# A change to a kernel

A Trainium2 kernel in raw Bass. Each change is traced through the code before it is run; then its result is given, and at the end why.

## The inputs

From the reference program:

~~~python
D_MODEL = 1024
BATCH = 1
SEQ = 256
DEPTH = 2
CHUNK = 64
EPS = 1e-6
N_A = DEPTH // 2
N_B = DEPTH - N_A
A_CHUNK = 128
A_DFF = 2 * D_MODEL
A_GROUPS = 8
A_GROUP_DIM = A_DFF // A_GROUPS
B_HEADS = 16
B_HEAD_DIM = D_MODEL // B_HEADS
N_LEFT_CHUNKS = 8
BAND = (N_LEFT_CHUNKS + 1) * CHUNK
MAX_REL = 256
ATTN_SCALE = B_HEAD_DIM ** -0.5
NEG_INF = -1e30
FFN_HIDDEN = -(-8 * D_MODEL // (3 * 256)) * 256
DEPTH_2 = 1
MEM_LEN = 256
HEAD_DIM = 64
NSA_HEADS = 8
NSA_KV_HEADS = 2
NSA_GROUP = NSA_HEADS // NSA_KV_HEADS
SB_HEADS = 8
MIX_WIDTH = (NSA_HEADS + SB_HEADS) * HEAD_DIM
CMP_LEN = 32
CMP_STRIDE = 16
CMP_HIDDEN = 256
SEL_BLOCK = 64
SEL_TOPK = 16
WINDOW = 512
Q_BLOCK = 128
ROT_DIM = HEAD_DIM // 4
ROPE_THETA = 500000.0
MEM_HEADS = 4
D_FF = 2816
NORM_EPS = 1e-6
NEG = -1e30
FORCE_SCORE = 1e4
KV_W = NSA_KV_HEADS * HEAD_DIM
IN_COLS = sum(IN_SPLITS)
_drawn_inputs = setup_inputs
def setup_inputs(seed=0):
    out = dict(first_inputs(seed))
    for name, value in second_inputs(seed + 1).items():
        if name != "x":
            out[name + "_2"] = value
    return out
def setup_inputs(seed=0):
    import zlib
    import numpy as np
    out = dict(_drawn_inputs(seed))
    spreads = {}
    factors = {'a_sgu_norm': 5.47,
     'kv_norm': 8.0,
     'b_norm': 8.0,
     'b_rel_bias': 5.303,
     'ffn_norm': 2.988,
     'nsa_q_norm_2': 8.0,
     'nsa_kc_norm_2': 8.0,
     'nsa_ks_norm_2': 8.0,
     'nsa_kw_norm_2': 8.0,
     'cmp_pos_k_2': 8.0,
     'cmp_pos_v_2': 3.128,
     'mem_x_norm_2': 8.0,
     'mem_kv_norm_2': 8.0,
     'mem_q_norm_2': 8.0,
     'mem_k_norm_2': 8.0,
     'ffn2_norm_2': 3.257}
    for name, (base, spread) in spreads.items():
        noise = np.random.default_rng([zlib.crc32(name.encode()), seed]).standard_normal(out[name].shape)
        drawn = base * np.exp(spread * noise) if base else spread * noise
        out[name] = __import__('jax').numpy.asarray(drawn.astype(out[name].dtype))
    for name, factor in factors.items():
        out[name] = (out[name] * factor).astype(out[name].dtype)
    return out
~~~

## The kernel

This version passes the check below. Parts that the changes do not touch are left out, as marked.

~~~python
from contextlib import ExitStack
import numpy as np
import concourse.bass as bass
from concourse import mybir
P = 128
F32 = mybir.dt.float32
F32R = mybir.dt.float32r
I32 = mybir.dt.int32
ALU = mybir.AluOpType
ACT = mybir.ActivationFunctionType
AX_X = mybir.AxisListType.X
TOK = 256
TT = TOK // P
D = 1024
KD = D // P
HEAD = 64
# ... lines 17 to 25 left out
B_HEADS = 16
# ... lines 27 to 36 left out
BLK = 512
# ... lines 38 to 57 left out
def build(nc, ins, out):
# ... lines 59 to 138 left out
    def banks(k):
        n_at[0] += k
        return n_at[0] - k
    def splits(k):
        m_at[0] += k
        return banks(k), m_at[0] - k
# ... lines 145 to 154 left out
        return dict(norm=tr, c=c, tr=t, cd=blocks(2), mem=between)
# ... lines 156 to 162 left out
    def banks_list(n):
        return list(range(banks(n), n_at[0]))
    def freed(n):
        before = len([x for x in ACT_FREED if x < n])
        return (s_afree, before + 1) if n in ACT_FREED else (s_tfree, n + 1 - before)
# ... lines 168 to 176 left out
    N_MIX = banks(16)
    M_MIX = m_at[0]
    m_at[0] += 8
    C_WOUT = blocks(2)
    F = [ffn_numbers()]
    T_KV = tile_splits()
    T_Q = tile_splits()
# ... lines 184 to 203 stand in the diff
    F.append(ffn_numbers())
    T_MIX2 = tile_splits()
    C_MIN = blocks(4)
    N_CSEL = banks(1)
    N_SB = [banks(4)]
    N_HEADS = banks(3)
    N_SB.append(banks(4))
    ACT_FREED = [n + h for n in N_SB for h in range(4)]
    C_MKV = blocks(1)
    STEPS2 = [(0, 0, (0, 1, 2, 3)), (0, 1, (0, 1, 2, 3))] + [(1, w, js) for w in range(2) for js in ((0, 1), (2, 3))]
    K_SW = 12
    N_S2, N_P2, T_ON = [], [], []
    N_S2.append(banks(2))
    N_S2.append(banks(2))
    N_P2.append(banks(2))
    N_CHT = banks(1)
    N_S2.append(banks(2))
    N_P2.append(banks(2))
    N_CKV = banks(2)
    N_S2.append(banks(2))
    N_P2.append(banks(2))
# ... lines 225 to 227 left out
    N_P2.append(banks(2))
    N_CP = banks(1)
    N_S2.append(banks(2))
    N_P2.append(banks(2))
    N_CO = banks(2)
    T_ON.append(splits(1))
    N_P2.append(banks(2))
    N_MKT = banks(1)
    T_ON.append(splits(1))
    C_MO = blocks(2)
    K_MATT = 24
    T_MX, N_MQT, N_S3, N_P3, T_MEMO = [splits(2), splits(2)], [], [], [], []
    N_MQT.append(banks(1))
    N_S3.append(banks(2))
    N_P3.append(banks(2))
    N_MQT.append(banks(1))
    N_S3.append(banks(2))
    T_MEMO.append(splits(1))
    N_P3.append(banks(2))
    T_FFN3 = [splits(2)]
    T_MEMO.append(splits(1))
# ... lines 249 to 255 stand in the diff
        def sem(name):
            return ctx.enter_context(nc.semaphore(name))
        acc = [ctx.enter_context(nc.psum_tensor(f"acc{i}", [P, BLK], F32)) for i in range(4)]
        tb = [ctx.enter_context(nc.psum_tensor(f"turn{i}", [P, BLK], F32)) for i in range(4)]
        raw = sb("raw", [P, RAW, UNIT])
# ... lines 261 to 274 left out
        xn = sb("xn", [P, TT, D])
# ... lines 276 to 279 left out
        after = sb("after", [P, P])
# ... lines 281 to 301 left out
        with ExitStack() as s:
# ... lines 303 to 305 left out
            val = sb("val", [P, TT, D], where=s)
            sc1 = sb("sc1", [P, 2, 2, BLK], where=s)
            pt1 = sb("pt1", [P, 2, BLK], where=s)
            mx1 = sb("mx1", [P, 12, 4], where=s)
            nm1 = sb("nm1", [P, 12, 4], where=s)
            sum1 = sb("sum1", [P, TT, B_HEADS], where=s)
            rs1 = sb("rs1", [P, TT, B_HEADS], where=s)
# ... lines 313 to 347 left out
                cmp_hl = [sb(f"cmp_{x}", [P, 2, 16, 32], F32R, where=s2) for x in ("high", "low")]
# ... lines 349 to 386 left out
        s_turned = sem("bank_filled")
        s_thi = sem("turned_high")
        s_tfree = sem("bank_read")
# ... lines 390 to 393 left out
        s_vstat = sem("v_squares")
        s_spr = sem("spatial_scaled")
        s_prod = sem("mixed_ready")
        s_max = sem("score_max")
        s_exp = sem("exp_done")
# ... lines 399 to 404 stand in the diff
        s_mixl = sem("mixer_loads")
        s_meml = sem("memory_loaded")
        s_ang = sem("angles_reduced")
        s_trig = sem("trig_done")
# ... lines 409 to 420 left out
        s_afree = sem("stick_weights")
# ... lines 422 to 441 left out
        def xt_rows(buf, hl, t, q):
            return xt[buf][:, hl, 4 * q:4 * q + 4, t * P:(t + 1) * P]
# ... lines 444 to 448 left out
        def spread(ap, dims):
            return bass.AP(ap.tensor, ap.offset, [list(ap.ap[0])] + dims)
# ... lines 451 to 483 left out
        def _(pool):
            chain = [0]
            def link(i):
                chain[0] += 1
                i.then_inc(s_pch, 1)
                pool.wait_ge(s_pch, chain[0])
# ... lines 490 to 514 left out
            def rsqrt_of(dst, src, n, width, ready, value, done):
                pool.wait_ge(ready, value)
# ... lines 517 to 565 left out
            pool.wait_ge(s_read, F[0]["cd"] + 2)
            table = ins["b_rel_bias"]
            pool.dma_start(rel[:], bass.AP(table.tensor, 2 * TOK + 1 - 384, [[1, P], [2 * TOK + 1, B_HEADS], [1, TOK]])
                           ).then_inc(s_stage, 16)
            pool.wait_ge(s_stage, 16)
# ... lines 571 to 579 stand in the diff
            row_rsqrts(2)
            load_gain(G_FINAL)
            load_gain(G_FFN2)
            row_rsqrts(4)
            load_gain(G_MIX)
# ... lines 585 to 587 left out
            for i, v in enumerate(THETA ** (-np.arange(0, ROT, 2, dtype=np.float32) / np.float32(ROT))):
                link(nc.gpsimd.memset(freq[:, i:i + 1], float(np.float32(v))))
            link(nc.gpsimd.memset(posi[:], 0))
            for i, name in enumerate(("nsa_q_norm_2", "nsa_ks_norm_2", "nsa_kw_norm_2", "nsa_kc_norm_2")):
                pool.dma_start(gain12[:, i, :], across(ins[name], HEAD)).then_inc(s_mixl, 16)
            for i, x in enumerate("kv"):
# ... lines 594 to 607 left out
        def _(act):
            done = [0]
            def split_to(n):
                for u in range(done[0], min(n, N_UNITS)):
# ... lines 612 to 615 left out
                    nc.scalar.activation(w_hi[:, u % RING, 0:kt * w], raw[:, u % RAW, 0:kt * w],
                                         ACT.Copy).then_inc(s_hi, 1)
                done[0] = max(done[0], n)
            def squares(r, t, src, ready, value, plain=None):
                act.wait_ge(ready, value)
# ... lines 621 to 625 left out
            def high(n, dst):
                act.wait_ge(s_turned, n + 1)
                src = tb[n % 4][:]
                if len(dst.shape) == 3:
                    src = src.rearrange("p (k n) -> p k n", k=dst.shape[1])
                nc.scalar.activation(dst, src, ACT.Copy).then_inc(s_thi, 1)
# ... lines 632 to 643 left out
            def ffn(f):
                u0, c0, tr = U_FFN[f][0], F[f]["c"], F[f]["tr"]
                for b in range(FFN_NB):
# ... lines 647 to 649 left out
                    if b == 0:
                        act.wait_ge(s_rstd, RSQRTS.index((R_FFN[f], 1)) + 1)
# ... lines 652 to 665 left out
            def high_half(u, i):
                half = slice(i * UNIT // 2, (i + 1) * UNIT // 2)
                nc.scalar.activation(w_hi[:, u, half], raw[:, u % RAW, half], ACT.Copy).then_inc((s_phi, s_hi)[i], 1)
# ... lines 669 to 701 left out
            norm_stage(R_FFN0, 0, C_WOUT, F[0]["norm"], U_WOUT + 8)
            ffn(0)
            norm_stage(R_KV, 1, F[0]["cd"], T_KV, U_V)
            def read_values(b):
                act.wait_ge(s_used, U_V + 2 * b + 2)
                for t in range(TT):
                    last = nc.scalar.activation(val[:, t, b * BLK:(b + 1) * BLK], acc[2 * ((C_V + b) % 2) + t][:],
                                                ACT.Copy)
                last.then_inc(s_read, 1)
            def read_kq(i):
                act.wait_ge(s_used, U_KQ + i + 1)
                dst = (kt_, qt)[i % 2][:, 2 * (i // 2):2 * (i // 2) + 2, :].rearrange("p k n -> p (k n)")
                nc.scalar.activation(dst, acc[2 - 2 * (i % 2)][:], ACT.Copy).then_inc(s_kq, 1)
            def exps(i):
                g, t, js = STEPS1[i]
                nk = keys_of(t)
                for half in range(2):
                    act.wait_ge(s_max, 2 * i + half + 1)
                    for e, j in enumerate(js):
                        seg = sc1[:, i % 2, half, e * nk:(e + 1) * nk]
# ... lines 722 to 729 stand in the diff
                high_rows(T_Q, 1, t)
            split_to(U_KQ + 2)
            read_values(1)
            split_to(U_KQ + 4)
            read_kq(0)
# ... lines 735 to 739 left out
            split_to(U_KQ + 7)
            read_kq(3)
            split_to(U_KQ + 8)
            exps(1)
            read_kq(4)
# ... lines 745 to 753 stand in the diff
            read_kq(7)
# ... lines 755 to 760 stand in the diff
            high_rows(F[1]["norm"], 0, 0)
            split_to(U_O + 6)
            squares(R_FFN1, 0, X, s_row, 3, squares_out[:])
            split_to(U_O + 8)
            high_rows(F[1]["norm"], 0, 1)
# ... lines 766 to 772 left out
            high_rows(F[2]["norm"], 0, 0)
# ... lines 774 to 776 left out
            high_rows(F[2]["norm"], 0, 1)
# ... lines 778 to 785 left out
            def read_sqk(b, i):
                act.wait_ge(s_used, U_SQK[b] + i + 1)
                dst = (sqt, skt)[i][:, 2 * b:2 * b + 2, :].rearrange("p k n -> p (k n)")
                nc.scalar.activation(dst, acc[2 * i][:], ACT.Copy).then_inc(s_kq, 1)
            def stick_logs(b):
                if b:
                    act.wait_ge(s_sbpv, b)
                for h in range(4):
                    n = N_SB[b] + h
                    act.wait_ge(s_turned, n + 1)
                    nc.scalar.activation(stick[:, h, :], tb[n % 4][:, 0:384], ACT.Softplus, scale=SCALE).then_inc(s_sp, 1)
            def stick_weights(b):
                for h in range(4):
                    act.wait_ge(s_tri, 4 * b + h + 1)
                    nc.scalar.activation(stick[:, h, :], tb[(N_SB[b] + h) % 4][:, 0:384], ACT.Exp,
                                         scale=SCALE).then_inc(s_afree, 1)
            def stick_high(b):
                act.wait_ge(s_used, U_SQK[1] + 2)
                act.wait_ge(s_sbpv, b + 1)
                nc.scalar.activation(pair(xt_hl(0), 0, 4 + 2 * b), acc[(3, 1)[b]][:], ACT.Copy).then_inc(s_sbhi, 1)
            def exps2(i):
                t, w, js = STEPS2[i]
                nk = keys_of(t)
                for g in range(2):
# ... lines 810 to 815 left out
                    last.then_inc(s_afree, 1)
            def exps3(t):
                for half in range(2):
# ... lines 819 to 825 left out
                    last.then_inc(s_afree, 1)
            def high_memo(t):
                n = T_MEMO[t][0]
                act.wait_ge(s_turned, n + 1)
                nc.scalar.activation(xt[0][:, 0, 0:2, t * P:(t + 1) * P],
                                     tb[n % 4][:, 0:256].rearrange("p (k n) -> p k n", k=2), ACT.Copy).then_inc(s_thi, 1)
            split_to(U_MIN + 6)
            act.wait_ge(s_built, 3)
            nc.scalar.activation(ident_r[:], ident[:], ACT.Copy).then_inc(s_masks, 1)
            nc.scalar.activation(unseen_r[:], unseen[:], ACT.Copy).then_inc(s_masks, 1)
            nc.scalar.activation(ahead_r[:], ahead[:], ACT.Copy).then_inc(s_masks, 1)
# ... lines 837 to 850 left out
            nc.scalar.activation(cmp_hl[0][:], cmp_g, ACT.Copy).then_inc(s_chi, 1)
# ... lines 852 to 910 left out
        def _(dve):
# ... lines 912 to 914 left out
            def link(i):
                chain[0] += 1
                i.then_inc(s_dch, 1)
                dve.wait_ge(s_dch, chain[0])
            def split_to(n):
                for u in range(done[0], min(n, N_UNITS)):
                    kt, w, _ = units[u]
                    dve.wait_ge(s_hi, u + 1)
                    V.tensor_tensor(w_lo[:, u % RING, 0:kt * w], raw[:, u % RAW, 0:kt * w],
                                    w_hi[:, u % RING, 0:kt * w].bitcast(F32), ALU.subtract).then_inc(s_lo, 1)
                done[0] = max(done[0], n)
            def low(n, m, dst, hi):
                dve.wait_ge(s_thi, m + 1)
                src = tb[n % 4][:]
                if len(dst.shape) == 3:
                    src = src.rearrange("p (k n) -> p k n", k=dst.shape[1])
                V.tensor_tensor(dst, src, hi.bitcast(F32), ALU.subtract).then_inc(s_tfree, 1)
# ... lines 932 to 936 left out
            def scaled(src, r, g, t, dst=None, done=None):
                dve.wait_ge(s_rstd, RSQRTS.index((r, t)) + 1)
# ... lines 939 to 942 left out
            def gained(g, t, ready, value):
                dve.wait_ge(ready, value)
                dve.wait_ge(s_gain[g % 2], 16 * (g // 2 + g % 2))
                V.tensor_tensor(xn[:, t, :], X[:, t, :], gain_rows[:, g % 2, :], ALU.mult).then_inc(s_xn, 1)
# ... lines 947 to 1000 left out
            def copy_bank(n, dst, cols=BLK):
                dve.wait_ge(s_turned, n + 1)
                V.tensor_copy(dst, tb[n % 4][:, 0:cols]).then_inc(s_tfree, 1)
            def first_gained(t):
                dve.wait_ge(s_x[t], 16)
                for i in range(2):
                    dve.wait_ge(s_gainp, i + 1)
                    half = slice(i * BLK, (i + 1) * BLK)
                    V.tensor_tensor(xn[:, t, half], X[:, t, half], acc[2 * i + 1][:], ALU.mult).then_inc((s_xh, s_xn)[i], 1)
# ... lines 1010 to 1024 left out
            def mix_steps(b):
                for pos in MIX_AT.get(b, ()):
                    what, gp, i = MIX_ORDER[pos]
                    n = N_MIX + pos
                    if what == "mix":
                        dve.wait_ge(s_turned, n + 1)
                        V.tensor_tensor(mixed[:], tb[n % 4][:], sgu_gain[:, gp * BLK:(gp + 1) * BLK],
                                        ALU.mult).then_inc(s_tfree, 1)
                        dve.wait_ge(s_tfree, n + 1)
# ... lines 1034 to 1060 left out
            norm_stage(0, C_WOUT, U_WOUT + 7, None, R_FFN0, G_FFN0, F[0]["norm"])
# ... lines 1062 to 1065 left out
            def rel_bias(t, half, js, nk):
                first = rel[:, 2 * js[0] + half, 0:nk]
                return bass.AP(first.tensor, first.offset + nk - 1, [list(first.ap[0]), [2 * TOK, len(js)], [-1, nk]])
            def shift(i):
                g, t, js = STEPS1[i]
                nk, nh = keys_of(t), len(js)
                for half in range(2):
                    n = N_S1[i] + half
                    dve.wait_ge(s_turned, n + 1)
# ... lines 1075 to 1081 stand in the diff
            def shares(i):
                for half in range(2):
# ... lines 1084 to 1099 stand in the diff
            split_to(U_KQ + 6)
            dve.wait_ge(s_rel, 1)
            shift(0)
            shares(0)
# ... lines 1104 to 1113 stand in the diff
            low_out(1, 0)
            shares(3)
            split_to(U_O + 3)
            low_out(0, 0)
# ... lines 1118 to 1125 stand in the diff
            low_out(0, 1)
            residual(2, C_O, U_O + 3, 0)
            gained(G_FFN1, 0, s_row, 3)
            split_to(U_O + 5)
            low_rows(F[1]["norm"], 0, 0)
# ... lines 1131 to 1134 left out
            low_rows(F[1]["norm"], 0, 1)
# ... lines 1136 to 1141 left out
            low_rows(F[2]["norm"], 0, 0)
# ... lines 1143 to 1188 left out
            dve.wait_ge(*freed(N_CSEL))
            for i in range(2):
                for g in range(2):
                    V.tensor_tensor(cmp_g[:, i, :, 16 * g:16 * g + N_CMP],
                                    spread(cmp_a[:, i, g, :], [[1, 16], [8, N_CMP]]),
                                    spread(pe_t[:, i, :], [[1, 16], [0, N_CMP]]), ALU.add).then_inc(s_cg, 1)
# ... lines 1195 to 1212 left out
            V.tensor_tensor(cmp_hl[1][:], cmp_g, cmp_hl[0][:].bitcast(F32), ALU.subtract).then_inc(s_clo, 1)
# ... lines 1214 to 1229 left out
            def stick_low(b):
                dve.wait_ge(s_sbhi, b + 1)
                V.tensor_tensor(pair(xt_hl(0), 1, 4 + 2 * b), acc[(3, 1)[b]][:], pair(xt_hl(0), 0, 4 + 2 * b).bitcast(F32),
                                ALU.subtract).then_inc(s_sbo, 1)
            split_to(U_MIN + 15)
            for i in range(2):
                dve.wait_ge(s_turned, N_HEADS + i + 1)
                dst = z[:, :, 2 * i * P:2 * (i + 1) * P].rearrange("p t (j n) -> p j t n", j=2)
                V.tensor_copy(dst, tb[(N_HEADS + i) % 4][:].rearrange("p (j t n) -> p j t n", j=2, t=2)
                              ).then_inc(s_tfree, 1)
# ... lines 1240 to 1243 left out
            def turned_hidden():
                dve.wait_ge(s_turned, N_CHT + 1)
# ... lines 1246 to 1252 left out
                last.then_inc(s_tfree, 1)
# ... lines 1254 to 1259 left out
            def compressed_heads():
                n = N_CKV
                dve.wait_ge(s_turned, n + 1)
                V.tensor_copy(kcn[:, 2, :], tb[n % 4][0:32, 0:HEAD]).then_inc(s_tfree, 1)
                dve.wait_ge(*freed(n))
                link(V.tensor_tensor(kcn[:, 0, :], kcn[:, 2, :], kcn[:, 2, :], ALU.mult))
                V.tensor_reduce(hss[0:32, 24:25], kcn[:, 0, :], AX_X, ALU.add).then_inc(s_hsq, 1)
                dve.wait_ge(s_turned, n + 2)
                V.tensor_tensor(vbd[:], spread(tb[(n + 1) % 4][:], [[0, 8], [1, HEAD]]),
                                spread(heads_of[:], [[1, 8], [0, HEAD]]), ALU.mult).then_inc(s_tfree, 1)
# ... lines 1270 to 1276 left out
            def compressed_scores():
                for g in range(2):
                    n = N_CS + g
                    dve.wait_ge(s_turned, n + 1)
                    V.tensor_tensor(shares[:, :, g],
                                    tb[n % 4][:, 0:P].rearrange("p (t j n) -> p t j n", t=2, j=4),
                                    spread(cmp_add[:], [[16, 2], [0, 4], [1, 16]]), ALU.add).then_inc(s_tfree, 1)
                dve.wait_ge(*freed(N_CS + 1))
                link(V.tensor_reduce(cmx[:], rows, AX_X, ALU.max))
                V.tensor_tensor(rows, rows, spread(cmx[:], [[1, 16], [0, 16]]), ALU.subtract).then_inc(s_cmx, 1)
            def compressed_shares():
                dve.wait_ge(s_cexp, 1)
                for g in range(2):
                    p4 = shares[:, :, g]
                    V.tensor_tensor(p4, p4, spread(cmp_keep[:], [[16, 2], [0, 4], [1, 16]]), ALU.mult).then_inc(s_cp, 1)
# ... lines 1292 to 1299 left out
            def compressed_out():
                for t in range(TT):
                    n = N_CO + t
                    dve.wait_ge(s_turned, n + 1)
                    V.tensor_tensor(heads3(on[:, t, :]), heads3(tb[n % 4][:]), per_head(wgt[:, 0, t, :]), ALU.mult
                                    ).then_inc(s_tfree, 1)
            def largest(n, nh, mx, nm):
                dve.wait_ge(s_turned, n + 1)
# ... lines 1308 to 1313 left out
            def shares2(i):
                for g in range(2):
                    if i:
                        dve.wait_ge(s_pv, K_SW + 2 * i - 1 + g)
                    copy_bank(N_P2[i] + g, pt2[:, g, :])
            def part_out(w, t):
# ... lines 1320 to 1322 left out
                dve.wait_ge(s_pv, K_SW + 2 * last_step + 2)
                V.tensor_tensor(heads3(xn[:, t, w * BLK:(w + 1) * BLK]), heads3(acc[1 + 2 * w][:]),
                                per_head(wgt[:, w + 1, t, :]), ALU.mult).then_inc(s_swr, 1)
            def sum_out(t):
                dve.wait_ge(*freed(N_CO + t))
                dve.wait_ge(s_swr, 2 * t + 2)
                link(V.tensor_tensor(on[:, t, :], on[:, t, :], xn[:, t, 0:BLK], ALU.add))
                V.tensor_tensor(on[:, t, :], on[:, t, :], xn[:, t, BLK:D], ALU.add).then_inc(s_o, 1)
            def low_on(t):
                low(T_ON[t][0], T_ON[t][1], xt_rows(0, 1, t, 0), xt_rows(0, 0, t, 0))
            def memory_keys():
# ... lines 1334 to 1339 left out
                V.tensor_tensor(heads, heads, spread(mrs[:, 8:16], [[4, TT], [1, 4], [0, HEAD]]), ALU.mult).then_inc(s_mq, 1)
# ... lines 1341 to 1346 left out
            def query_squares(t):
# ... lines 1348 to 1351 left out
                dve.wait_ge(s_rstd, RSQRTS.index((R_MEMX, t)) + 1)
                V.scalar_tensor_tensor(sums, sums, rx, spread(rx, [[0, 4]]), ALU.mult, ALU.mult).then_inc(s_hsq, 1)
# ... lines 1354 to 1358 left out
            def turned_queries(t):
                n = N_MQT[t]
                dve.wait_ge(s_turned, n + 1)
                V.tensor_copy(mqt[:, 0:2, t * P:(t + 1) * P], tb[n % 4][:, 0:256].rearrange("p (k n) -> p k n", k=2)
                              ).then_inc(s_tfree, 1)
            def shift3(t):
                for half in range(2):
                    n = N_S3[t] + half
                    mx = mx3[:, 2 * t + half, 0:2]
                    dve.wait_ge(s_turned, n + 1)
# ... lines 1369 to 1376 left out
            def memory_out(t):
                link(V.reciprocal(rs3[:, t, :], sum3[:, t, :]))
                dve.wait_ge(s_pv, K_MATT + 2 * t + 2)
                V.tensor_tensor(xn[:, t, 0:256].rearrange("p (h d) -> p h d", d=HEAD),
                                acc[2 + t][:, 0:256].rearrange("p (h d) -> p h d", d=HEAD),
                                spread(rs3[:, t, :], [[1, 4], [0, HEAD]]), ALU.mult).then_inc(s_o, 1)
            def low_memo(t):
# ... lines 1384 to 1386 left out
                V.tensor_tensor(lo, tb[n % 4][:, 0:256].rearrange("p (k n) -> p k n", k=2), hi.bitcast(F32),
                                ALU.subtract).then_inc(s_tfree, 1)
# ... lines 1389 to 1455 left out
        def _(pe):
            mm = nc.tensor.matmul
            def take(n):
                if n >= 4:
                    pe.wait_ge(*freed(n - 4))
                return tb[n % 4]
            def turn(n, sources, before=None):
                b = take(n)
                for i, src in enumerate(sources):
                    last = nc.tensor.transpose(b[:, i * P:(i + 1) * P], src, ident[:])
                    if i == 0 and before:
                        last.then_inc(before, 1)
                last.then_inc(s_turned, 1)
# ... lines 1469 to 1489 left out
            def by_columns_start(u0, c, src, tr, hooks={}, first_half=None):
                for t in range(TT):
                    tok = slice(t * P, (t + 1) * P)
                    if not (first_half and t == 0):
                        pe.wait_ge(*freed(tr[t][0] + 1))
                    for i in range(4):
# ... lines 1496 to 1498 left out
                        if t == 0 and first_half:
                            first_half(i)
                            pe.wait_ge(*freed(tr[t][0] + i % 2))
# ... lines 1502 to 1556 left out
            def ffn(f, g, tail, hooks={}, late=False):
# ... lines 1558 to 1570 left out
                by_rows_all(ud, FFN_NB, F[f]["cd"], ht_hl, lambda i: pe.wait_ge(*freed(tr[i][0])),
                            lambda: turn_hidden(FFN_NB - 1), tail)
            def mix_steps(b):
                for pos in MIX_AT.get(b, ()):
# ... lines 1575 to 1577 left out
                    if what == "mix":
# ... lines 1579 to 1582 left out
                        last.then_inc(s_turned, 1)
# ... lines 1584 to 1601 left out
            def mixed_turned(i):
                pe.wait_ge(*freed(N_MIX + MIX_ORDER.index(("tr", i // 2, i % 2))))
# ... lines 1604 to 1619 left out
            def scores(i):
                g, t, js = STEPS1[i]
                nk = keys_of(t)
                pe.wait_ge(s_kq, 4 * (g + 1) - 2 * (i % 3 == 0))
                banks2 = [take(N_S1[i] + half) for half in range(2)]
                for e, j in enumerate(js):
                    for half in range(2):
                        rows = slice(HEAD * half, HEAD * half + HEAD)
                        last = mm(banks2[half][:, e * nk:(e + 1) * nk], qt[rows, j, t * P:(t + 1) * P], kt_[rows, j, 0:nk],
                                  start=True, stop=True)
                        if e == len(js) - 1:
                            last.then_inc(s_turned, 1)
            def turn_shares(i):
                for half in range(2):
                    pe.wait_ge(s_exp, 2 * i + half + 1)
                    turn(N_P1[i] + half, [sc1[:, i % 2, half, e * P:(e + 1) * P] for e in range(4)])
            def values(i):
                g, t, js = STEPS1[i]
                nk = keys_of(t)
                if i in (3, 5):
# ... lines 1640 to 1655 stand in the diff
                    if k % 4 == 2 and between:
                        between()
                    pe.wait_ge(s_lo, u + 1)
                    last = product(acc[2 * ((C_O + half) % 2) + t][:], [xt[0][:, hl, k, t * P:(t + 1) * P] for hl in range(2)],
                                   weights(u, k % 2, D, half * BLK, BLK), k == 0, k == KD - 1)
                    if (t, half) == (1, C_O % 2) and k % 2 == 1:
                        last.then_inc(s_used, 1)
                return last
# ... lines 1664 to 1667 left out
            pe.wait_ge(*freed(T_Q[1][0] + 1))
# ... lines 1669 to 1676 left out
            values(0)
            kq_tile(4, 0)
            scores(1)
            kq_tile(4, 1)
            kq_tile(5, 0)
# ... lines 1682 to 1715 stand in the diff
            turn_rows(F[1]["norm"], G_FFN1, 0)
            out_tile(1, near, 1)
            ffn(1, G_FFN1, lambda: turn_rows(F[2]["norm"], G_FFN2, 0), late=True)
            ffn(2, G_FFN2, lambda: turn_rows(T_MIX2, G_MIX, 0))
            by_columns_start(U_MIN, C_MIN, xt_hl(0), T_MIX2, {(0, 3): lambda: turn_rows(T_MIX2, G_MIX, 1)})
            def sqk_tile(b, i, e):
# ... lines 1722 to 1724 left out
                for k in range(KD):
                    last = product(acc[2 * i][:, e * TOK:(e + 1) * TOK], weights(u, k, 256, e * P, P),
# ... lines 1727 to 1729 left out
            def compressed_inputs():
# ... lines 1731 to 1739 left out
                last.then_inc(s_turned, 1)
            def stick_group(j, two, stop):
                diagonal = spread(unseen_r[:], [[0, 2], [1, P]])
                for c0, n, k0 in ((0, TOK, 0), (TOK, P, P)):
                    for half in range(2):
                        rows = slice(HEAD * half, HEAD * half + HEAD)
                        mm(two[half][:, c0:c0 + n], skt[rows, j, k0:k0 + P], sqt[rows, j, TOK - n:TOK],
                           start=k0 == 0, stop=False)
                return [mm(bank[:].rearrange("p (a n) -> p a n", a=2)[:, :, 0:P], ident_r[:], diagonal, start=False, stop=stop)
                        for bank in two]
            def stick_scores(b):
                pe.wait_ge(s_masks, 3)
                for j in range(2):
                    two = [take(N_SB[b] + 2 * j + half) for half in range(2)]
                    for last in stick_group(2 * b + j, two, True):
                        last.then_inc(s_turned, 1)
            def stick_sums(b, j):
                two = [tb[(N_SB[b] + 2 * j + half) % 4] for half in range(2)]
                pe.wait_ge(s_sp, 4 * b + 2 * j + 2)
                stick_group(2 * b + j, two, False)
                for half in range(2):
                    h = 2 * j + half
                    mm(two[half][:, 0:384], upto[:], stick[:, h, :], start=False, stop=False)
# ... lines 1763 to 1769 stand in the diff
                    mm(o[:, c0:c0 + TOK], z[:, 0, v0:v0 + HEAD], stick[:, h, 0:TOK], start=True, stop=False)
                    last = mm(o[:, c0 + P:c0 + TOK], z[:, 1, v0:v0 + HEAD], stick[:, h, TOK:384], start=False, stop=True)
                last.then_inc(s_sbpv, 1)
            def compressed_unit(n):
                i, l0 = n // 2, 8 * (n % 2)
                pe.wait_ge(s_lo, U_CMP + n + 1)
                for l in range(l0, l0 + 8):
                    last = product(acc[0][0:32, i * CMP_HID:(i + 1) * CMP_HID], [x[:, i, l, :] for x in cmp_hl],
                                   weights(U_CMP + n, l % 8, CMP_HID), l == 0, l == 15)
                last.then_inc(s_used, 1)
            def memory_product(i, t):
                pe.wait_ge(s_lo, U_MKV + i + 1)
                for k in range(KD):
                    last = product(acc[2 - 2 * t][:, i * 256:(i + 1) * 256],
# ... lines 1784 to 1787 left out
            def turned_hidden():
# ... lines 1789 to 1793 left out
                last.then_inc(s_turned, 1)
            def compressed_heads():
                pe.wait_ge(*freed(N_CHT))
# ... lines 1797 to 1799 left out
                last.then_inc(s_turned, 1)
# ... lines 1801 to 1803 left out
                last.then_inc(s_turned, 1)
            def compressed_keys():
                pe.wait_ge(s_ckn, 1)
                b = take(N_CKT)
                nc.tensor.transpose(b[:, 0:32], kcn[:, 0:2, :], ident[0:32, 0:32]).then_inc(s_turned, 1)
            def compressed_scores():
                pe.wait_ge(*freed(N_CKT))
                for g in range(2):
# ... lines 1812 to 1818 left out
                    last.then_inc(s_turned, 1)
            def compressed_shares():
# ... lines 1821 to 1825 left out
                last.then_inc(s_turned, 1)
            def compressed_out():
                pe.wait_ge(*freed(N_CP))
                for t in range(TT):
                    b = take(N_CO + t)
                    last = mm(b[:], cmp_st[:, t * P:(t + 1) * P], vbd[:].rearrange("p h d -> p (h d)"), start=True, stop=True)
                    last.then_inc(s_turned, 1)
            def scores2(i):
                t, w, js = STEPS2[i]
                nk, nh = keys_of(t), len(js)
# ... lines 1836 to 1841 left out
                for bank in banks2:
                    mm(bank[:].rearrange("p (h k) -> p h k", h=nh)[:, :, nk - P:nk], ident_r[:],
                       spread(ahead_r[:], [[0, nh], [1, P]]), start=False, stop=True).then_inc(s_turned, 1)
            def turn_shares2(i):
                for g in range(2):
                    pe.wait_ge(*freed(N_S2[i] + g))
                    turn(N_P2[i] + g, [sc2[:, i % 2, g, e * P:(e + 1) * P] for e in range(4)])
            def values2(i):
                t, w, js = STEPS2[i]
                nk = keys_of(t)
                if t == 1 and js[0] == 0:
                    pe.wait_ge(s_swr, w + 1)
                for g in range(2):
                    pe.wait_ge(*freed(N_P2[i] + g))
# ... lines 1856 to 1862 left out
                    last.then_inc(s_pv, 1)
            def turn_on(t):
                pe.wait_ge(s_o, 5 + t)
# ... lines 1866 to 1943 left out
            pe.wait_ge(*freed(T_ON[0][0]))
# ... lines 1945 to 1950 left out
            def memory_query(t):
                pe.wait_ge(s_lo, U_MQ + 1)
                pe.wait_ge(*freed(T_MX[t][0] + 1))
# ... lines 1954 to 1961 left out
            def memory_scores(t):
                pe.wait_ge(*freed(N_MQT[t]))
                two = [take(N_S3[t] + half) for half in range(2)]
                for j in range(2):
                    for half in range(2):
# ... lines 1967 to 1969 left out
                        if j == 1:
                            last.then_inc(s_turned, 1)
            def memory_turn(t):
                for half in range(2):
                    pe.wait_ge(*freed(N_S3[t] + half))
                    turn(N_P3[t] + half, [sc3[:, t, half, e * P:(e + 1) * P] for e in range(4)])
            def memory_values(t):
                for half in range(2):
                    pe.wait_ge(*freed(N_P3[t] + half))
# ... lines 1979 to 1983 left out
                    last.then_inc(s_pv, 1)
            def turn_memo(t):
                pe.wait_ge(s_o, 7 + t)
                turn(T_MEMO[t][0], [xn[:, t, k * P:(k + 1) * P] for k in range(2)])
            def memo_tile(t):
                pe.wait_ge(s_lo, U_MEMO + 1)
                pe.wait_ge(*freed(T_MEMO[t][0]))
# ... lines 1991 to 2000 left out
            pe.wait_ge(*freed(T_ON[1][0]))
# ... lines 2002 to 2046 left out
~~~

## The check

Each version is built for the chip and then run in the instruction-level simulator with its race detector on. The run must end, and the outputs must be finite and agree with the reference within bounds. A version can fail by a data race, a semaphore race, a deadlock, NaN or inf, wrong values, a read of memory that it has not written, or a refusal by the build. The simulator fills memory that was never written with NaN and refuses most reads of bytes that still belong to an earlier tile.

## Change 1, to the kernel above

~~~diff
--- before.py
+++ after.py
@@ -184,20 +184,23 @@
     C_V = blocks(2)
     STEPS1 = [(g, t, [4 * g + j for j in js]) for g in range(2)
               for t, js in ((1, (0, 1)), (1, (2, 3)), (0, (0, 1, 2, 3)))]
-    N_S1, N_P1, T_O = [], [], {}
-    for i in range(3):
+    N_S1, N_P1, N_R1 = [], [], {}
+    OUT_AT = [(1, 0), (0, 0), (1, 1), (0, 1)]
+    for i in range(2):
         N_S1.append(banks(2))
         N_P1.append(banks(2))
     N_S1.append(banks(2))
-    T_O[1, 0] = splits(1)
+    N_R1[1, 0] = banks(1)
     N_P1.append(banks(2))
-    T_O[0, 0] = splits(1)
+    N_S1.append(banks(2))
+    N_R1[0, 0] = banks(1)
+    N_P1.append(banks(2))
     for i in (4, 5):
         N_S1.append(banks(2))
-    for i in (4, 5):
-        N_P1.append(banks(2))
-    T_O[1, 1] = splits(1)
-    T_O[0, 1] = splits(1)
+    N_P1.append(banks(2))
+    N_R1[1, 1] = banks(1)
+    N_P1.append(banks(2))
+    N_R1[0, 1] = banks(1)
     C_O = blocks(2)
     F.append(ffn_numbers(True))
     T_MEM = F[1]["mem"]
@@ -249,7 +252,7 @@
     T_FFN3.append(splits(2))
     C_MEMO = blocks(2)
     F.append(ffn_numbers(tr=T_FFN3))
-    ACT_FREED += [n + g for n in N_S2 + N_S3 for g in range(2)]
+    ACT_FREED += [n + g for n in N_S2 + N_S3 for g in range(2)] + list(N_R1.values())
     with ExitStack() as ctx:
         def sb(name, shape, dt=F32, where=ctx):
             return where.enter_context(nc.sbuf_tensor(name, shape, dt))
@@ -399,6 +402,10 @@
         s_pv = sem("pv_done")
         s_kq = sem("keys_queries_read")
         s_o = sem("attn_out")
+        s_rs = sem("attn_sums_inverted")
+        s_wide = sem("attn_sums_spread")
+        s_ohi = sem("attn_out_high")
+        s_olo = sem("attn_out_low")
         s_xs = sem("x_scaled")
         s_stage = sem("stage_loads")
         s_rel = sem("rel_masked")
@@ -571,9 +578,13 @@
             nc.gpsimd.memset(rel[0:HEAD, :, 0:HEAD], NEG).then_inc(s_rel, 1)
             pool.wait_ge(s_rel, 1)
             load_gain(G_FFN1)
+            for i, (t, g) in enumerate(OUT_AT):
+                pool.wait_ge(s_rs, i + 1)
+                nc.gpsimd.tensor_copy(xn[:, t, g * BLK:(g + 1) * BLK].rearrange("p (h d) -> p h d", d=HEAD),
+                                      spread(rs1[:, t, 8 * g:8 * g + 8], [[1, 8], [0, HEAD]])).then_inc(s_wide, 1)
             row_rsqrts(2)
             load_gain(G_MEMKV)
-            pool.wait_ge(s_tfree, F[1]["norm"][1][0] + 2)
+            pool.wait_ge(*freed(F[1]["norm"][1][0] + 1))
             pool.dma_start(xn[:], ins["mem_2"][0].rearrange("(t p) d -> p t d", p=P)).then_inc(s_meml, 16)
             for i, name in enumerate(("mem_q_norm_2", "mem_k_norm_2")):
                 pool.dma_start(mgain[:, i], across(ins[name], HEAD)).then_inc(s_meml, 16)
@@ -722,8 +733,14 @@
                         last = nc.scalar.activation(seg, seg, ACT.Exp, bias=nm1[:, 2 * i + half, e:e + 1],
                                                     accum_out=sum1[:, t, 2 * j + half:2 * j + half + 1])
                     last.then_inc(s_exp, 1)
+            def read_sums(t, g):
+                n = N_R1[t, g]
+                act.wait_ge(s_turned, n + 1)
+                nc.scalar.activation(xn[:, t, g * BLK:(g + 1) * BLK], tb[n % 4][:], ACT.Copy).then_inc(s_afree, 1)
             def high_out(t, g):
-                high(T_O[t, g][0], xt_rows(0, 0, t, g))
+                act.wait_ge(s_o, OUT_AT.index((t, g)) + 1)
+                nc.scalar.activation(xt_rows(0, 0, t, g), xn[:, t, g * BLK:(g + 1) * BLK].rearrange("p (k n) -> p k n", k=4),
+                                     ACT.Copy).then_inc(s_ohi, 1)
             split_to(U_KQ + 1)
             read_values(0)
             for t in range(TT):
@@ -745,9 +762,11 @@
             split_to(U_O + 1)
             exps(2)
             read_kq(5)
+            read_sums(1, 0)
             split_to(U_O + 2)
             exps(3)
             read_kq(6)
+            read_sums(0, 0)
             high_out(1, 0)
             split_to(U_O + 3)
             high_out(0, 0)
@@ -755,6 +774,8 @@
             split_to(U_O + 4)
             exps(4)
             exps(5)
+            read_sums(1, 1)
+            read_sums(0, 1)
             high_out(1, 1)
             high_out(0, 1)
             split_to(U_O + 5)
@@ -1075,7 +1096,7 @@
                     s3 = sc1[:, i % 2, half, :].rearrange("p (h k) -> p h k", h=nh)
                     V.scalar_tensor_tensor(s3, tb[n % 4][:].rearrange("p (h k) -> p h k", h=nh), SCALE,
                                            rel_bias(t, half, js, nk), ALU.mult, ALU.add).then_inc(s_tfree, 1)
-                    dve.wait_ge(s_tfree, n + 1)
+                    dve.wait_ge(*freed(n))
                     link(V.tensor_reduce(mx1[:, 2 * i + half, 0:nh], s3, AX_X, ALU.max))
                     V.tensor_scalar(nm1[:, 2 * i + half, 0:nh], mx1[:, 2 * i + half, 0:nh], -1.0, None,
                                     ALU.mult).then_inc(s_max, 1)
@@ -1084,16 +1105,18 @@
                     if i:
                         dve.wait_ge(s_pv, 2 * i - 1 + half)
                     copy_bank(N_P1[i] + half, pt1[:, half, :])
+            def sums_inverted(t, g):
+                dve.wait_ge(s_exp, 2 * (3 * g + 3 - t))
+                V.reciprocal(rs1[:, t, 8 * g:8 * g + 8], sum1[:, t, 8 * g:8 * g + 8]).then_inc(s_rs, 1)
             def heads_out(t, g):
-                rs = rs1[:, t, 8 * g:8 * g + 8]
-                dve.wait_ge(s_exp, 2 * (3 * g + 3 - t))
-                link(V.reciprocal(rs, sum1[:, t, 8 * g:8 * g + 8]))
+                dve.wait_ge(*freed(N_R1[t, g]))
                 dve.wait_ge(s_pv, 2 * (3 * g + 3 - t))
-                V.tensor_tensor(xn[:, t, g * BLK:(g + 1) * BLK].rearrange("p (h d) -> p h d", d=HEAD),
-                                acc[2 * t + 1][:].rearrange("p (h d) -> p h d", d=HEAD),
-                                spread(rs, [[1, 8], [0, HEAD]]), ALU.mult).then_inc(s_o, 1)
+                both = xn[:, t, g * BLK:(g + 1) * BLK]
+                V.tensor_tensor(both, acc[2 * t + 1][:], both, ALU.mult).then_inc(s_o, 1)
             def low_out(t, g):
-                low(T_O[t, g][0], T_O[t, g][1], xt_rows(0, 1, t, g), xt_rows(0, 0, t, g))
+                dve.wait_ge(s_ohi, OUT_AT.index((t, g)) + 1)
+                V.tensor_tensor(xt_rows(0, 1, t, g), xn[:, t, g * BLK:(g + 1) * BLK].rearrange("p (k n) -> p k n", k=4),
+                                xt_rows(0, 0, t, g).bitcast(F32), ALU.subtract).then_inc(s_olo, 1)
             split_to(U_KQ + 1)
             for t in range(TT):
                 low_rows(T_Q, 1, t)
@@ -1104,10 +1127,12 @@
             split_to(U_KQ + 8)
             shift(1)
             shares(1)
+            sums_inverted(1, 0)
             shift(2)
             split_to(U_O + 1)
             heads_out(1, 0)
             shares(2)
+            sums_inverted(0, 0)
             shift(3)
             split_to(U_O + 2)
             heads_out(0, 0)
@@ -1118,8 +1143,10 @@
             shift(4)
             shift(5)
             shares(4)
+            sums_inverted(1, 1)
             heads_out(1, 1)
             shares(5)
+            sums_inverted(0, 1)
             split_to(U_O + 4)
             low_out(1, 1)
             heads_out(0, 1)
@@ -1640,16 +1667,20 @@
                     pe.wait_ge(s_o, 2 - t)
                 for half in range(2):
                     pe.wait_ge(*freed(N_P1[i] + half))
-                    for e, j in enumerate(js):
-                        h = 2 * j + half
-                        for kk in range(t + 1):
-                            last = mm(acc[2 * t + 1][:, (h % 8) * HEAD:(h % 8 + 1) * HEAD],
-                                      pt1[:, half, e * nk + kk * P:e * nk + (kk + 1) * P],
-                                      val[:, kk, h * HEAD:(h + 1) * HEAD], start=kk == 0, stop=kk == t)
-                    last.then_inc(s_pv, 1)
-            def turn_heads_out(t, g, ready):
-                pe.wait_ge(s_o, ready)
-                turn(T_O[t, g][0], [xn[:, t, k * P:(k + 1) * P] for k in range(4 * g, 4 * g + 4)])
+                for e, j in enumerate(js):
+                    for kk in range(t + 1):
+                        for half in range(2):
+                            h = 2 * j + half
+                            last = mm(acc[2 * t + 1][HEAD * half:HEAD * half + HEAD, (j % 4) * P:(j % 4 + 1) * P],
+                                      val[:, kk, h * HEAD:(h + 1) * HEAD],
+                                      pt1[:, half, e * nk + kk * P:e * nk + (kk + 1) * P], start=kk == 0, stop=kk == t)
+                            if e == len(js) - 1 and kk == t:
+                                last.then_inc(s_pv, 1)
+            def turn_sums(t, g):
+                pe.wait_ge(s_wide, OUT_AT.index((t, g)) + 1)
+                turn(N_R1[t, g], [xn[:, t, k * P:(k + 1) * P] for k in range(4 * g, 4 * g + 4)])
+            def out_ready(t, g):
+                pe.wait_ge(s_olo, OUT_AT.index((t, g)) + 1)
             def out_tile(t, half, g, between=None):
                 for k in range(4 * g, 4 * g + 4):
                     u = U_O + k // 2
@@ -1682,34 +1713,35 @@
             turn_shares(1)
             scores(2)
             kq_tile(5, 1)
+            turn_sums(1, 0)
             values(1)
             kq_tile(6, 0)
             turn_shares(2)
             scores(3)
             kq_tile(6, 1)
+            turn_sums(0, 0)
             values(2)
-            turn_heads_out(1, 0, 1)
             kq_tile(7, 0)
             turn_shares(3)
-            turn_heads_out(0, 0, 2)
             kq_tile(7, 1)
             values(3)
             scores(4)
-            pe.wait_ge(*freed(T_O[0, 0][0]))
             pe.wait_ge(s_kq, 8)
+            out_ready(0, 0)
             near, far = C_O % 2, 1 - C_O % 2
             out_tile(0, far, 0, lambda: scores(5))
             out_tile(0, near, 0)
             turn_shares(4)
+            turn_sums(1, 1)
             values(4)
             turn_shares(5)
+            turn_sums(0, 1)
             pe.wait_ge(s_o, 3)
             out_tile(1, far, 0)
-            turn_heads_out(1, 1, 3)
             values(5)
-            pe.wait_ge(*freed(T_O[1, 1][0]))
-            out_tile(1, far, 1, lambda: turn_heads_out(0, 1, 4))
-            pe.wait_ge(*freed(T_O[0, 1][0]))
+            out_ready(1, 1)
+            out_tile(1, far, 1)
+            out_ready(0, 1)
             out_tile(0, near, 1)
             out_tile(0, far, 1).then_inc(s_half, 1)
             out_tile(1, near, 0)
@@ -1763,7 +1795,7 @@
                     mm(two[half][:, P:TOK], after[:], stick[:, h, TOK:384], start=False, stop=True).then_inc(s_tri, 1)
             def stick_values(b):
                 for h in range(4):
-                    pe.wait_ge(s_afree, 4 * b + h + 1)
+                    pe.wait_ge(*freed(N_SB[b] + h))
                     half, c0 = h % 2, (h // 2) * TOK
                     v0 = AT_SV + (4 * b + h) * HEAD
                     o = acc[(3, 1)[b]][HEAD * half:HEAD * half + HEAD, :]
~~~

### Trace

**Step 1, the hunks in order.**
- Numbering: `T_O` splits go and `N_R1` single banks come in. The places of the single banks among the S1/P1 banks change.
- `ACT_FREED` gains the four `N_R1` banks.
- New semaphores `s_rs`, `s_wide`, `s_ohi`, `s_olo`.
- Pool: four spread copies rs1 → xn; the raw wait before the memory DMA becomes `freed(...)`.
- ACT: `read_sums` (bank → xn); `high_out` now reads xn.
- ACT order: four `read_sums` calls added.
- DVE: `shift` waits `freed(n)`; `sums_inverted`, `heads_out` and `low_out` are new or rewritten.
- DVE order: four `sums_inverted` calls.
- PE: `values` writes heads on partitions; `turn_sums`, `out_ready`.
- PE order: `turn_heads_out` gone.
- `stick_values` waits `freed(N_SB[b] + h)`.

**Step 2, bank numbers.** Relative to the first: S0=0,1; P0=2,3; S1=4,5; P1=6,7; S2=8,9; R10=10; P2=11,12; S3=13,14; R00=15; P3=16,17; S4=18,19; S5=20,21; P4=22,23; R11=24; P5=25,26; R01=27. The total is 28, as before (12+12+4). PE issues scores(2), turn_sums(1,0), turn_shares(2), scores(3), turn_sums(0,0), turn_shares(3), scores(4), scores(5) through `between` at k=2, turn_shares(4), turn_sums(1,1), turn_shares(5), turn_sums(0,1). That is number order, so each `s_turned >= n + 1` names its own bank.

**Step 3, release counts.** Do two counters still agree with `freed`? DVE frees 0-9, 11-14, 16-23, 25-26 in program order; ACT frees 10, 15, 24, 27 in order. For n=11, `before` is 1 and the DVE wait is one less. Raw waits: `shift` and Pool's are converted. The one in DVE `mix_steps` precedes these banks, so no R bank lies below it. `stick_values` for b=0, h=0 now gets 4+1=5 on `s_afree`. `s_thi` loses four increments together with four `m` numbers.

**Step 4, the product.** Does the new layout match? `lhsT` is val [key, 64] and `rhs` is pt1 [key, 128 tokens]; the output is 64×128 at partitions 64·half, columns (j%4)·128. `turn_sums` turns xn block k=j: column 64·half+d becomes that partition, holding rs of head 2j+half. `sum1` column is `2 * j + half`, the same head. Both operands are F32, and `scores` already runs F32. An output at partition 64 with M=64 is a legal column tile.

**Step 5, accumulate bits.** For t=1 the matmuls run kk=0 half 0 (start), kk=0 half 1 (start), kk=1 half 0, kk=1 half 1. Could the second start clear the first half's bits? The Trainium skill's PSUM page states that a start clears one bank over only the quadrants written; halves use quadrants 0-1 and 2-3, so the open sums survive. A later e starts only after the earlier pair has closed, and its data stay.

**Step 6, s_pv.** Two increments per call, at e last and kk==t, half 0 then half 1. Each is the last reader of its `pt1` half, and matmuls complete in program order per the skill's TensorE page. `shares(i)` waits 2i-1+half, so pt1 reuse is ordered. `heads_out(1,0)` waits 4, `(0,0)` 6, `(1,1)` 10, `(0,1)` 12: all the right steps.

**Step 7, xn.** Chain for (1,0): Pool writes after `s_rs` 1, PE turns after `s_wide` 1, ACT overwrites after `s_turned`, DVE multiplies in place after `freed(N_R1)`, ACT reads after `s_o` 1, DVE low after `s_ohi` 1. Every handover has a wait. Former T_Q rows in xn were turned before the scores that lead to `s_rs`. The next writer, `gained(G_FFN1, 0, ...)`, follows `low_out(0, 1)` on DVE, which waits `s_ohi` 4. The memory DMA is later still. The multiply has one PSUM input; the GpSimd copy is SBUF only.

**Step 8, xt[0].** The removed turn sat after kq_tile(6,1). Can `high_out(1,0)` now overwrite key inputs early? `s_o` 1 only implies values(1), which PE issues before kq_tile(6,0), so that wait alone is insufficient. ACT's own order supplies more: `read_kq(6)` waits `U_KQ + 7` and `read_sums(0,0)` waits a turn issued after kq_tile(6,1). Tile 7 is a query tile (`(kt_, qt)[i % 2]`), whose rows are in buffer 1 (`high_rows(T_Q, 1, t)`). The overwrite is ordered.

**Step 9, acc banks.** far is acc[2+t], near acc[t]. `out_tile(1, far, 0)` writes acc[3] after `s_o` 3, when heads_out(1,1) has read it. values(5) writes acc[1] after `s_o` 2. `out_tile(1, near, 0)` writes acc[1] after `out_ready(0,1)`, which implies `s_o` 4. values(3) keeps `s_o` 1.

**Step 10, deadlock, first R.** PE at turn_sums(1,0) needs Pool, which needs `sums_inverted(1,0)` after shares(1); that needs turn_shares(1) and values(0), both earlier on PE. `s_exp` 4 comes from exps(1). Bank 10 needs 6, freed by shares(1). ACT read_sums(1,0) follows exps(2), fed by shift(2) after scores(2). scores(3) takes 14 and needs bank 10 freed, already reached.

**Step 11, middle and last.** turn_sums(0,0): bank 15 needs 11 (shares(2)); `s_exp` 6. scores(4) bank 19 needs 15, read by ACT before high_out(1,0). `out_ready(0,0)` needs low_out(0,0), from values(2) and ACT; no later PE work. At the end, heads_out(1,1) needs read_sums(1,1), behind exps(5), which needs shift(5), earlier on DVE. turn_sums(0,1) needs shares(5) then `s_rs` 4; shares(5) needs turn_shares(5) and `s_pv` 10, both earlier on PE. Bank 27 needs 23. heads_out(0,1) needs values(5), which needs nothing from R01. No cycle appears.

**Step 12, Pool position.** Pool now blocks on attention before `row_rsqrts(2)`. If those were the KV rows, this would hang. The helper bodies and lines 517-565 are left out; the call follows `load_gain(G_FFN1)` and precedes `G_MEMKV`, which fits the FFN1 rows, whose squares ACT issues only after high_out(0,1).

**Step 13, weighing.** No fault follows from a printed line. The riskiest new access is `high_out(1, 0)` into xt[0], closed by `read_kq(6)` ahead of it on ACT. The remaining doubt is an unprinted raw wait on `s_tfree` and the Pool order of step 12. The forecast is a pass.

Verdict before the run: it passes the check (chance of passing: 84 in 100).

### Result

The version passed the check. It also gave the right result on a Trainium2 chip.

## Why change 1 passed

A near version deadlocked:

~~~text
DeadlockException: Deadlock detected!
simulate(): machine quiescent with 26 timeline(s) still parked — deadlock:
  core 0 I-1219: parked on SemWait { wait: SyncWait { sync_type: semaphore, id: 133, ant_name: Some("score_max"), wait_mode: sem_ge_imm, wait_value: Some(7), wait_reg: None }, receive_overhead_ns: 8 }
  core 0 I-222: parked on SemWait { wait: SyncWait { sync_type: semaphore, id: 116, ant_name: Some("weights_low"), wait_mode: sem_ge_imm, wait_value: Some(71), wait_reg: None }, receive_overhead_ns: 0 }
[cut]
~~~

From that version to this one:

~~~diff
--- before.py
+++ after.py
@@ -585,5 +585,5 @@
             row_rsqrts(2)
             load_gain(G_MEMKV)
-            pool.wait_ge(s_tfree, F[1]["norm"][1][0] + 2)
+            pool.wait_ge(*freed(F[1]["norm"][1][0] + 1))
             pool.dma_start(xn[:], ins["mem_2"][0].rearrange("(t p) d -> p t d", p=P)).then_inc(s_meml, 16)
             for i, name in enumerate(("mem_q_norm_2", "mem_k_norm_2")):
@@ -1097,5 +1097,5 @@
                     V.scalar_tensor_tensor(s3, tb[n % 4][:].rearrange("p (h k) -> p h k", h=nh), SCALE,
                                            rel_bias(t, half, js, nk), ALU.mult, ALU.add).then_inc(s_tfree, 1)
-                    dve.wait_ge(s_tfree, n + 1)
+                    dve.wait_ge(*freed(n))
                     link(V.tensor_reduce(mx1[:, 2 * i + half, 0:nh], s3, AX_X, ALU.max))
                     V.tensor_scalar(nm1[:, 2 * i + half, 0:nh], mx1[:, 2 * i + half, 0:nh], -1.0, None,
~~~

The easiest place to break was the count on `s_tfree`. ACT now releases the four `N_R1` banks on `s_afree`, so a bank number no longer equals DVE's release count. `dve.wait_ge(*freed(n))` in `shift` and `pool.wait_ge(*freed(F[1]["norm"][1][0] + 1))` keep the counts right.

The near version had `dve.wait_ge(s_tfree, n + 1)`. Counted from the first score bank, `shift(3)` takes banks 13 and 14. Bank 10 is ACT's, so DVE's own increment for bank 13 brings `s_tfree` to 13 above the base. The raw wait asked for 14, and DVE, parked on it, could never issue the next increment. `freed(13)` gives 13+1-1 = 13.

The message fits: `exps(3)` waits `2 * i + half + 1` = 7 on `score_max`, the value that `shift(3)` half 0 would have posted. The `weights_low` wait for 71 is not PE's: PE stands in `turn_shares(3)`, which waits 7 on `s_exp`, and every split it needs up to there comes before `shift(3)` on DVE. It is likely a wait of the weight loads, whose lines are left out, for a split that stands behind `shift(3)`.

Pool's raw wait would have asked for four releases too many at its point. The near run stops before it, so its own effect is not run. The deciding rule comes from the code (`freed`, `ACT_FREED`); the message confirms it.

The trace in hindsight. The forecast was right. Step 3 decided it: it separated DVE's and ACT's releases, found the one-lower wait past bank 10, and noted that "`shift` and Pool's are converted". It did not work out that a raw wait at bank 13 would ask for one release too many.



Step 12 was a guess from left-out helper bodies, and step 4's remark on `scores` rests on unprinted declarations, though `val` and `pt1` are printed as F32. Step 13 named `xt[0]` as the riskiest access; the near run points to the release counts instead. The pass settles both doubts left there: no unprinted raw `s_tfree` wait blocks the run, and Pool's order does not hang. The chip run gave the right result too.

To carry over. When some banks of a numbered PSUM rotation move to another engine's release semaphore, recount every wait that equates bank number with release count, including an engine's waits on its own increments, for the first bank after the moved one.
